# A change to a kernel

A Trainium2 kernel in raw Bass. Each change is traced through the code before it is run; then its result is given, and at the end why.

## The inputs

From the reference program:

~~~python
D_MODEL = 2048
BATCH = 1
SEQ = 256
DEPTH = 1
PLE_DIM = 256
D_MIX = D_MODEL
MLSTM_HEADS = 4
MLSTM_HEAD_DIM = (D_MIX // 2) // MLSTM_HEADS
MLSTM_WIDTH = MLSTM_HEADS * MLSTM_HEAD_DIM
MLSTM_CHUNK = 64
FOX_HEADS = 8
FOX_HEAD_DIM = (D_MIX - MLSTM_WIDTH) // FOX_HEADS
FOX_WIDTH = FOX_HEADS * FOX_HEAD_DIM
FOX_BLOCK = 128
D_FF = ((8 * D_MODEL // 3 + 255) // 256) * 256
CONV_WIDTH = 3
EPS = 1e-6
IN_SIZES = (MLSTM_WIDTH, MLSTM_WIDTH, MLSTM_WIDTH, MLSTM_WIDTH, MLSTM_HEADS, MLSTM_HEADS,
            FOX_WIDTH, FOX_WIDTH, FOX_WIDTH, FOX_HEADS)
IN_TOTAL = sum(IN_SIZES)
CHUNK = 64
LEFT_CHUNKS = 8
BAND = LEFT_CHUNKS + 1
N_HEADS = 16
HEAD_DIM = 64
ATTN_WIDTH = N_HEADS * HEAD_DIM
MAX_REL = 128
POOL_WINDOWS = (2, 4, 8, 16)
N_POOL_GROUPS = len(POOL_WINDOWS)
POOL_WIDTH = D_MODEL // 2
POOL_GROUP = POOL_WIDTH // N_POOL_GROUPS
IN_WIDTH = 3 * ATTN_WIDTH + POOL_WIDTH + 2 * D_MODEL
D_FF_2 = ((8 * D_MODEL + 3 * 256 - 1) // (3 * 256)) * 256
def setup_inputs(seed=0):
    out = dict(first_inputs(seed))
    for name, value in second_inputs(seed + 1).items():
        if name != "x":
            out[name + "_2"] = value
    return out
def setup_inputs(seed=0):
    import zlib
    import numpy as np
    out = dict(_drawn_inputs(seed))
    spreads = {}
    factors = {'mlstm_out_g': 6.953,
     'fox_q_g': 8.0,
     'fox_k_g': 8.0,
     'ffn_norm_g': 3.861,
     'conv_b': 5.473,
     'ple_norm_g': 64.0,
     'norm_mix_2': 7.353,
     'rel_bias_2': 30.205,
     'pool_scale_2': 21.942,
     'norm_ffn_2': 22.087,
     'norm_final_2': 7.413}
    for name, (base, spread) in spreads.items():
        noise = np.random.default_rng([zlib.crc32(name.encode()), seed]).standard_normal(out[name].shape)
        drawn = base * np.exp(spread * noise) if base else spread * noise
        out[name] = __import__('jax').numpy.asarray(drawn.astype(out[name].dtype))
    for name, factor in factors.items():
        out[name] = (out[name] * factor).astype(out[name].dtype)
    return out
~~~

## The kernel

This version passes the check below. Parts that the changes do not touch are left out, as marked.

~~~python
from contextlib import ExitStack
import concourse.bass as bass
from concourse import mybir
F32 = mybir.dt.float32
F32R = mybir.dt.float32r
ALU = mybir.AluOpType
ACT = mybir.ActivationFunctionType
AX = mybir.AxisListType
ds = bass.ds
P = 128
SLOTS = 4
KS = 2
# ... lines 13 to 15 left out
def sandwich_kernel(nc, A, out, bias_scratch):
    S, D = A["x"].shape[1:]
    T = S // P
    KD = D // P
    NB = D // W
    MH, FH = A["mlstm_gate_bias"].shape[1] // 2, A["fox_f_bias"].shape[1]
    MW = A["mlstm_out_g"].shape[1]
    MD = MW // MH
    FD = A["fox_q_g"].shape[1]
    FF = A["w_down"].shape[1]
    KF = FF // P
    PLE = A["p"].shape[3]
    AH, RB = A["rel_bias_2"].shape[1:]
    G = A["pool_w_2"].shape[1]
    PG = A["pool_w_2"].shape[2]
    AW = A["w_branch_a_2"].shape[1]
# ... lines 32 to 34 left out
    POOL_WINDOWS = [2 ** (g + 1) for g in range(G)]
    NG = 2 * MH + FH
    assert (S, D, MH, MD, FH, FD) == (256, 2048, 4, 256, 8, 128) and FF % W == 0 and KF % KS == 0 and NB == 4
    assert PLE == KS * P and AD == 64 and MAXREL == P and PG == 2 * P and G * PG == D // 2
    def rows(w, c0, k0, n):
        return w[k0 * P:(k0 + n) * P, ds(c0, W)].rearrange("(k p) c -> p k c", p=P)
    w_in, w_out, w_up, w_down = A["w_in"][0], A["w_out"][0], A["w_up"][0], A["w_down"][0]
    w_gate, w_proj = A["w_ple_gate"][0], A["w_ple_proj"][0]
    w_in2, w_a2, w_b2, w_out2 = A["w_in_2"][0], A["w_branch_a_2"][0], A["w_branch_b_2"][0], A["w_out_2"][0]
    w_gu2, w_dn2 = A["w_gate_up_2"][0], A["w_down_2"][0]
    FOX0 = 4 * MW + 2 * MH
    def mlstm_rows(h, which, k):
        v = w_in[k * P:(k + 1) * P, 2 * MW * which:2 * MW * (which + 1)]
        return v.rearrange("p (j h c) -> p h j c", j=2, h=MH)[:, ds(h, 1)].rearrange("p o j c -> p (o j) c")
    def fox_rows(h, k):
        v = w_in[k * P:(k + 1) * P, FOX0:FOX0 + 3 * FH * FD]
        return v.rearrange("p (j h c) -> p h j c", j=3, h=FH)[:, ds(h, 1)].rearrange("p o j c -> p (o j) c")
    def rel_rows(b, k):
# ... lines 53 to 59 stand in the diff
        "up": (FF // W, 16, 1, (FF // W,) * 4),
        "down": (NB // 2, KF, 1, (NB, NB, 1, 0)),
        "proj": (NB // 2, 2, 1, (0, 0, 0, 0)),
        "gate": (NB // 2, 16, 1, (NB, NB, 0, 0)),
        "rel": (AH // 4, 16, 2, (AH, AH, AH, AH // 2 + G)),
# ... lines 65 to 67 left out
        "down2": (NB // 2, KF, 1, (0, 0, 0, 0)),
    }
    STAGE0, PAIR0, LAND0, DMAS = {}, {}, {}, {}
    USE0 = [{}, {}, {}, {}]
    stage = pair = land = 0
    use = [0, 0, 0, 0]
    for name, (pairs, stages, dmas, uses) in PHASES.items():
        STAGE0[name], PAIR0[name], LAND0[name], DMAS[name] = stage, pair, land, dmas
        for b in range(4):
            USE0[b][name] = use[b]
# ... lines 78 to 80 left out
    T1, T2, X1, X2 = range(4)
    class Window:
        def __init__(self, phase, i, first, stages, par, width=W, pair=None):
            self.i, self.first, self.n, self.par, self.width = i, first, stages, par, width
# ... lines 85 to 90 left out
        def slot(self, j):
            return (self.first + j) % SLOTS
        def stages_to(self, j):
            return self.i * self.per + (self.stage0 + self.first + j + 1)
        def landed(self, j):
            per_turn = 16 * self.dmas
            return self.i * (per_turn * self.per // SLOTS) + (self.land0 + per_turn * ((self.first + j) // SLOTS + 1))
# ... lines 98 to 112 left out
    with ExitStack() as ctx:
        def sb(name, shape, dt=F32, where=ctx):
            return where.enter_context(nc.sbuf_tensor(name, shape, dt))
        def sem(name):
            return ctx.enter_context(nc.semaphore(name))
# ... lines 118 to 123 left out
        xt_hi = sb("xt_hi", [P, KD, S], F32R)
        xt_lo = sb("xt_lo", [P, KD, S], F32R)
        sq_out = sb("sq_out", [P, W])
        ident = sb("ident", [P, P])
        anti = sb("anti", [P, P])
        ones = sb("ones", [P, S])
        gains = sb("gains", [P, 5 * KD + 2 * (MW // P) + 2])
        convs = sb("convs", [P, 4 * KF])
# ... lines 132 to 142 left out
        g_mix, g_ffn, g_ple, g_mix2, g_ffn2 = (KD * n for n in range(5))
# ... lines 144 to 147 left out
        NGAIN = g_fk + 1
        def group(tensors, where):
            return [sb(name, shape, dt, where) for name, shape, dt in tensors]
        with ExitStack() as start:
            gain_rows, conv_rows, bias_ext = group([
# ... lines 153 to 164 left out
        with ExitStack() as second:
# ... lines 166 to 168 left out
            mt_hi, mt_lo, s_s, rqt_s, rkt_s, rp_s, rpt_s, dt_s, pw = group([
                ("mt_hi", [P, KD, S], F32R), ("mt_lo", [P, KD, S], F32R),
                ("s_s", [P, 2, T, W], F32), ("rqt_s", [P, S], F32), ("rkt_s", [P, S], F32),
                ("rp_s", [P, 2, S + P], F32), ("rpt_s", [P, 2, S + P], F32),
                ("dt_s", [P, 2, S], F32), ("pw", [P, 2, PG], F32)], second)
        (yt_hi, yt_lo, wg_raw, wg_hi, wg_lo, bias_bc, gl, lsx, crow, cols, em, diag_m, diag_f, mask_m, mask_f,
         qk_s, v_s, so_s, qt_s, kt_s, dw_s, pt_s, y_s, f_s, fqk_s, fsq_s, fqt_s, fkt_s, fg_s, fp_s, fpt_s) = group([
            ("yt_hi", [P, KD, S], F32R), ("yt_lo", [P, KD, S], F32R),
            ("wg_raw", [P, KD, NG], F32), ("wg_hi", [P, KD, NG], F32R), ("wg_lo", [P, KD, NG], F32R),
            ("bias_bc", [P, NG], F32), ("gl", [P, T, NG], F32), ("lsx", [P, 8, T, MH + FH], F32),
            ("crow", [8, 6, S], F32), ("cols", [P, T, NG], F32), ("em", [P, T, MH], F32),
            ("diag_m", [MH, MH, S], F32), ("diag_f", [FH, FH, S], F32),
# ... lines 181 to 183 left out
            ("pt_s", [P, S + P], F32), ("y_s", [P, T, MD], F32),
            ("f_s", [P, 2, T, 3 * FD], F32), ("fqk_s", [P, T, 2 * FD], F32), ("fsq_s", [P, T, 2 * FD], F32),
            ("fqt_s", [P, S], F32), ("fkt_s", [P, S], F32), ("fg_s", [P, S + P], F32),
            ("fp_s", [P, S + P], F32), ("fpt_s", [P, S + P], F32)], ctx)
        acc = [[ctx.enter_context(nc.psum_tensor(f"acc{par}{t}", [P, W], F32)) for t in range(T)] for par in range(2)]
        bank = [ctx.enter_context(nc.psum_tensor(name, [P, W], F32)) for name in ("T1", "T2", "X1", "X2")]
        raw_landed = [sem(f"raw_landed{s}") for s in range(SLOTS)]
        hi_made = sem("hi_made")
        lo_made = sem("lo_made")
        stage_used = sem("stage_used")
        acc_read = [sem(f"acc_read{par}") for par in range(2)]
        bank_read = [sem(f"bank_read{b}") for b in range(4)]
        glu_hi = sem("glu_hi")
        slot_waited = sem("slot_waited")
        x_landed = [sem(f"x_landed{n}") for n in range(NB)]
        square_done = sem("square_done")
        meansq_done = sem("meansq_done")
        meansq_eps = sem("meansq_eps")
        rstd_done = sem("rstd_done")
        res_turned = sem("res_turned")
# ... lines 204 to 217 stand in the diff
        m_turned, m_kt, m_scored, m_decay, m_weight, m_probs = (sem(n) for n in (
            "m_turned", "m_kt", "m_scored", "m_decay", "m_weight", "m_probs"))
        m_qt, m_so, m_num, m_nd, m_dmax, m_den, m_rden, m_sq, m_eps, m_rs, m_comb, m_y, m_yturned, m_yhi = (sem(n) for n in (
            "m_qt", "m_so", "m_num", "m_nd", "m_dmax", "m_den", "m_rden", "m_sq", "m_eps", "m_rs", "m_comb", "m_y",
            "m_yturned", "m_yhi"))
        f_sq, f_ss, f_eps, f_rs, f_norm, f_turned, f_qt, f_scored, f_bias, f_logit, f_max, f_nmax, f_exp, f_rinv, f_probs, \
            f_pturned, f_out, f_yhi = (sem(n) for n in (
                "f_sq", "f_ss", "f_eps", "f_rs", "f_norm", "f_turned", "f_qt", "f_scored", "f_bias", "f_logit", "f_max",
                "f_nmax", "f_exp", "f_rinv", "f_probs", "f_pturned", "f_out", "f_yhi"))
        a_turned, g_turned, conv_step, hid_act, hid_hi, hid_lo = (sem(n) for n in (
            "a_turned", "g_turned", "conv_step", "hid_act", "hid_hi", "hid_lo"))
        p_landed, p_turned, p_hi, pp_made, gated, res_done = (sem(n) for n in (
            "p_landed", "p_turned", "p_hi", "pp_made", "gated", "res_done"))
        btile_landed, btile_made, pw_landed = sem("btile_landed"), sem("btile_made"), sem("pw_landed")
        r_turned, r_qt, r_pooled, r_scored, r_max, r_nmax, r_exp, r_rinv, r_probs, r_pturned, r_out, r_yhi, \
            y_pool, y_phi, r_vused = (sem(n) for n in (
                "r_turned", "r_qt", "r_pooled", "r_scored", "r_max", "r_nmax", "r_exp", "r_rinv", "r_probs", "r_pturned",
                "r_out", "r_yhi", "y_pool", "y_phi", "r_vused"))
        b_scaled, merged_made = sem("b_scaled"), sem("merged_made")
        gfin_landed, out_made, stored = sem("gfin_landed"), sem("out_made"), sem("stored")
# ... lines 238 to 243 left out
        def _(sp):
            for n in range(NB):
                sp.dma_start(xres[:, :, n * W:(n + 1) * W],
                             A["x"][0][:, n * W:(n + 1) * W].rearrange("(t p) c -> p t c", p=P)).then_inc(x_landed[n], 16)
# ... lines 248 to 317 left out
        def _(act):
            def hi(w, after={}):
                for j in range(w.n):
# ... lines 321 to 323 left out
                    act.activation(whi[:, s, :, 0:w.width], raw[:, s, :, 0:w.width], ACT.Copy).then_inc(hi_made, 1)
                    for piece in after.get(j, []):
                        piece()
            def square(phase, n, ready, count):
                norm = NORM[phase]
                act.wait_ge(ready, count)
                for t in range(T):
                    reached(act, square_done, T * (NB * norm + n) + t)
                    act.activation(sq_out[:], xres[:, t, n * W:(n + 1) * W], ACT.Square,
                                   accum_out=sumsq[:, norm, t, n:n + 1]).then_inc(square_done, 1)
            def split(phase, n, dst, gain):
                r = RES0[phase] + n
                for kk in range(4):
                    act.wait_ge(res_turned, 2 * r + 1 + kk // 2)
                    k = 4 * n + kk
# ... lines 339 to 374 stand in the diff
                act.wait_ge(stage_used, w.end())
                act.activation(qk_s[:, 0, :], acc[0][0][:], ACT.Copy, scale=rstd[:, 0, 0:1]).then_inc(acc_read[0], 1)
            def m_copy_qt(h):
                act.wait_ge(m_turned, 2 * h + 1)
                act.activation(qt_s[:, :, :].rearrange("p a b -> p (a b)"), bank[T1][:], ACT.Copy).then_inc(bank_read[T1], 1)
            def m_exp(h):
                act.wait_ge(bank_read[X2], USE0[X2]["mlstm"] + h + 1)
                act.activation(dw_s[:, 0:S], dw_s[:, 0:S], ACT.Exp, bias=cols[:, 0, ds(h, 1)]).then_inc(m_weight, 1)
                act.activation(dw_s[:, S:S + P], dw_s[:, S:S + P], ACT.Exp, bias=cols[:, 1, ds(h, 1)]).then_inc(m_weight, 1)
# ... lines 384 to 392 left out
                    act.activation(sq_out[:, 0:MD], bank[T1][:, t * MD:(t + 1) * MD], ACT.Square,
                                   scale=M_RDEN[:, t:t + 1], accum_out=M_MS[:, t:t + 1]).then_inc(m_sq, 1)
            def m_split(h):
                act.wait_ge(m_yturned, h + 1)
# ... lines 397 to 414 stand in the diff
                act.wait_ge(stage_used, w.end())
                act.activation(f_s[:, w.par, 0, :], acc[w.par][0][:, 0:3 * FD], ACT.Copy,
                               scale=rstd[:, 0, 0:1]).then_inc(acc_read[w.par], 1)
            def f_copy_qt(b):
                act.wait_ge(f_turned, b + 1)
                act.activation(fqt_s[:], bank[T1][:, 0:S], ACT.Copy, scale=gains[:, g_fq:g_fq + 1]).then_inc(f_qt, 1)
                act.activation(fkt_s[:], bank[T1][:, S:2 * S], ACT.Copy, scale=gains[:, g_fk:g_fk + 1]).then_inc(bank_read[T1], 1)
# ... lines 422 to 426 left out
            def f_copy_pt(b):
                act.wait_ge(f_pturned, b + 1)
                act.activation(fpt_s[:], bank[T2][:, 0:S + P], ACT.Copy).then_inc(bank_read[T2], 1)
            def f_split(b):
                act.wait_ge(f_out, b + 1)
                act.activation(yt_hi[:, ds(b + MW // P, 1), :].rearrange("p o c -> p (o c)"), bank[X2][:, 0:S], ACT.Copy).then_inc(f_yhi, 1)
# ... lines 433 to 439 left out
            _, m_last = pair_windows("mlstm", MH - 1)
# ... lines 441 to 445 left out
            with act.Fori(1, FH // 2) as i:
# ... lines 447 to 470 left out
            def ffn_gelu(i):
                act.wait_ge(bank_read[T2], USE0[T2]["up"] + i + 1)
                act.activation(hid[:], hid[:], ACT.Gelu).then_inc(hid_act, 1)
            def ffn_split(i):
                act.wait_ge(bank_read[X2], USE0[X2]["up"] + i + 1)
                act.activation(ht_hi[:, ds(4 * i, 4), :], hid[:], ACT.Copy).then_inc(hid_hi, 1)
            def glu_split(i):
                for half_ in range(2):
                    act.wait_ge(a_turned, 2 * (FF // W + i) + 1 + half_)
                    act.activation(ht_hi[:, ds(4 * i + 2 * half_, 2), :].rearrange("p a b -> p (a b)"), bank[T1 + half_][:],
                                   ACT.Copy).then_inc(glu_hi, 1)
# ... lines 482 to 494 left out
            def p_split():
                act.wait_ge(p_turned, 1)
                act.activation(pt_hi[:].rearrange("p a b -> p (a b)"), bank[X1][:], ACT.Copy).then_inc(p_hi, 1)
# ... lines 498 to 505 left out
            def pp_evac(n):
                w = proj_windows()[n]
                act.wait_ge(stage_used, w.end())
                act.activation(pp[:, 0, n * W:(n + 1) * W], acc[w.par][0][:], ACT.Copy).then_inc(acc_read[w.par], 1)
# ... lines 510 to 534 left out
            def r_copy_qt(b):
                act.wait_ge(r_turned, b + 1)
                act.activation(rqt_s[:], bank[T1][:, 0:S], ACT.Copy, scale=AD ** -0.5).then_inc(r_qt, 1)
                act.activation(rkt_s[:], bank[T1][:, S:2 * S], ACT.Copy).then_inc(bank_read[T1], 1)
# ... lines 539 to 546 left out
            def r_copy_pt(b):
                act.wait_ge(r_pturned, 2 * b + 1)
                act.activation(rpt_s[:, 0, :], bank[T1][:, 0:S + P], ACT.Copy).then_inc(bank_read[T1], 1)
            def r_split(b):
                act.wait_ge(r_out, b + 1)
                act.activation(xt_hi[:, ds(b, 1), :].rearrange("p o c -> p (o c)"), bank[X1][:, 0:S], ACT.Copy).then_inc(r_yhi, 1)
            def pool_split(g):
                act.wait_ge(y_pool, g + 1)
                for e in range(2):
                    act.activation(xt_hi[:, ds(2 * g + (AW // P + e), 1), :].rearrange("p o c -> p (o c)"), bank[X2][:, e * S:(e + 1) * S],
                                   ACT.Copy, scale=gains[:, ds(2 * g + (g_pool + e), 1)]).then_inc(y_phi, 1)
# ... lines 558 to 602 left out
            act.dma_start(gfin[:], A["norm_final_2"].rearrange("(o c) -> o c", o=1).partition_broadcast(P).rearrange("p o c -> p (o c)")).then_inc(gfin_landed, 16)
            for n in range(1, NB):
                hi(ws[n], {3: [lambda: square("down2", n - 1, acc_read[ws[n - 1].par], 2 * ws[n - 1].block + 2)]})
            square("down2", NB - 1, acc_read[ws[-1].par], 2 * ws[-1].block + 2)
        @block.vector
        def _(dve):
            def lo(w, after={}):
                for j in range(w.n):
                    s = w.slot(j)
                    dve.wait_ge(hi_made, w.stages_to(j))
                    dve.tensor_tensor(wlo[:, s, :, 0:w.width], raw[:, s, :, 0:w.width],
                                      whi[:, s, :, 0:w.width].bitcast(F32), ALU.subtract).then_inc(lo_made, 1)
# ... lines 615 to 618 left out
            def split(phase, n, dst_hi, dst_lo, gain):
                r = RES0[phase] + n
                for kk in range(4):
                    dve.wait_ge(split_hi, 4 * r + 2 * (kk // 2) + 2)
                    k = 4 * n + kk
                    src = bank[kk // 2][:, (kk % 2) * S:(kk % 2 + 1) * S]
                    high = flat(dst_hi[:, ds(k, 1), :]).bitcast(F32)
                    low = flat(dst_lo[:, ds(k, 1), :])
                    scale = 1.0 if gain is None else gains[:, gain + k:gain + k + 1]
                    done = dve.scalar_tensor_tensor(low, src, scale, high, ALU.mult, ALU.subtract)
                    if kk % 2:
                        done.then_inc(bank_read[kk // 2], 1)
            def add(n, w):
                dve.wait_ge(stage_used, w.end())
                for t in range(T):
                    x = xres[:, t, n * W:(n + 1) * W]
                    dve.tensor_tensor(x, acc[w.par][t][:], x, ALU.add).then_inc(acc_read[w.par], 1)
            def mean(phase):
# ... lines 637 to 647 stand in the diff
                instruction.then_inc(logit_step, 1)
                dve.wait_ge(logit_step, step[0])
            FG = slice(MH, NG)
            def logits():
                dve.wait_ge(logits_made, 1)
                dve.wait_ge(rstd_done, 1)
                dve.wait_ge(bias_landed, 32)
                for t in range(T):
# ... lines 656 to 662 stand in the diff
                dve.wait_ge(logit_exp, 1)
                logit(dve.tensor_scalar(lsx[:, 3], lsx[:, 2], 2.0, None, ALU.add))
                logit(dve.reciprocal(lsx[:, 4], lsx[:, 3]))
                logit(dve.tensor_tensor(lsx[:, 5], lsx[:, 2], lsx[:, 4], ALU.mult))
                logit(dve.tensor_tensor(lsx[:, 6], lsx[:, 5], lsx[:, 5], ALU.mult))
# ... lines 668 to 673 left out
            def row_scans():
                dve.wait_ge(rows_turned, 1)
                dve.wait_ge(const_made, N_CONST)
                one = ones[0:MH, :]
                dve.tensor_tensor_scan(crow[0:MH, 0], one, bank[X1][0:MH, S:2 * S], 0.0, ALU.mult, ALU.add).then_inc(row_step, 1)
                dve.tensor_tensor_scan(crow[0:FH, 4], ones[0:FH, :], bank[X2][0:FH, 0:S], 0.0, ALU.mult, ALU.add)\
# ... lines 680 to 686 stand in the diff
                dve.tensor_scalar(crow[0:FH, 5], crow[0:FH, 4], -1.0, None, ALU.mult).then_inc(row_step, 1)
                dve.wait_ge(row_step, 4)
                dve.tensor_scalar(crow[0:MH, 2], crow[0:MH, 2], -1.0, None, ALU.mult).then_inc(row_step, 1)
            def col_copy():
                dve.wait_ge(cols_turned, 1)
                dve.tensor_copy(cols[:, :, :].rearrange("p t c -> p (t c)"), bank[X1][:, 0:T * NG]).then_inc(bank_read[X1], 1)
            def m_evac_qk(w):
                dve.wait_ge(stage_used, w.end())
                dve.tensor_scalar(qk_s[:, 1, :], acc[0][1][:], rstd[:, 0, 1:2], None, ALU.mult).then_inc(acc_read[0], 1)
# ... lines 696 to 699 left out
            def m_log_decay(h):
                dve.wait_ge(m_scored, 2 * h + 1)
                dve.tensor_tensor(dw_s[:], bank[X2][:, 0:S + P], mask_m[:], ALU.add).then_inc(bank_read[X2], 1)
# ... lines 703 to 712 left out
            def m_denominator(h):
# ... lines 714 to 717 left out
                dve.wait_ge(bank_read[T2], USE0[T2]["mlstm"] + 3 * h + 2)
# ... lines 719 to 724 left out
            def m_output(h):
# ... lines 726 to 728 left out
                for t in range(T):
                    done = dve.scalar_tensor_tensor(y_s[:, t, :], bank[T1][:, t * MD:(t + 1) * MD], M_COMB[:, t:t + 1],
                                                    so_s[:, t, :], ALU.mult, ALU.mult)
                done.then_inc(bank_read[T1], 1)
            def m_split(h):
                dve.wait_ge(m_yhi, 2 * h + 2)
                for d in range(2):
                    done = dve.scalar_tensor_tensor(
                        flat(yt_lo[:, ds(2 * h + d, 1), :]), bank[T2][:, d * S:(d + 1) * S],
                        gains[:, ds(2 * h + (g_mlstm + d), 1)],
                        flat(yt_hi[:, ds(2 * h + d, 1), :]).bitcast(F32), ALU.mult, ALU.subtract)
                done.then_inc(bank_read[T2], 1)
            def mlstm(h, first):
# ... lines 742 to 748 stand in the diff
                    after_a = {0: [lambda: m_weights(prev)], 3: [lambda: m_evac_v(prev, pb)],
                               5: [lambda: m_denominator(prev)], 7: [lambda: m_mean(prev)]}
                    after_b[0] = [lambda: m_output(prev)]
# ... lines 752 to 757 stand in the diff
            def f_evac(b, w):
                dve.wait_ge(stage_used, w.end())
                dve.tensor_scalar(f_s[:, w.par, 1, :], acc[w.par][1][:, 0:3 * FD], rstd[:, 0, 1:2], None, ALU.mult)\
                    .then_inc(acc_read[w.par], 1)
            def f_sums(b):
                dve.wait_ge(f_sq, b + 1)
                dve.tensor_reduce(F_SS, fsq_s[:].rearrange("p t (j d) -> p (t j) d", d=FD), AX.X, ALU.add).then_inc(f_ss, 1)
                dve.wait_ge(f_ss, b + 1)
                dve.tensor_scalar(F_SS, F_SS, 1.0 / FD, EPS, ALU.mult, ALU.add).then_inc(f_eps, 1)
            def f_row_bias(b):
                dve.wait_ge(f_scored, 2 * b + 1)
                dve.scalar_tensor_tensor(fg_s[:, 0:P], bank[X2][:, 0:P], cols[:, 0, ds(b + 2 * MH, 1)], mask_f[:, 0:P],
                                         ALU.add, ALU.add)
                dve.scalar_tensor_tensor(fg_s[:, P:P + S], bank[X2][:, 0:S], cols[:, 1, ds(b + 2 * MH, 1)], mask_f[:, P:P + S],
                                         ALU.add, ALU.add).then_inc(bank_read[X2], 1)
            def f_logits(b):
                dve.wait_ge(f_scored, 2 * b + 2)
                dve.wait_ge(bank_read[X2], USE0[X2]["fox"] + 2 * b + 1)
                dve.scalar_tensor_tensor(fg_s[:], bank[X1][:, 0:S + P], FD ** -0.5, fg_s[:], ALU.mult, ALU.add)\
                    .then_inc(bank_read[X1], 1)
                dve.wait_ge(bank_read[X1], USE0[X1]["fox"] + b + 1)
# ... lines 779 to 788 left out
            def f_split(b):
                dve.wait_ge(f_yhi, b + 1)
                dve.tensor_tensor(flat(yt_lo[:, ds(b + MW // P, 1), :]), bank[X2][:, 0:S],
                                  flat(yt_hi[:, ds(b + MW // P, 1), :]).bitcast(F32), ALU.subtract).then_inc(bank_read[X2], 1)
# ... lines 793 to 889 left out
            def p_split():
                dve.wait_ge(p_hi, 1)
                dve.tensor_tensor(pt_lo[:].rearrange("p a b -> p (a b)"), bank[X1][:],
                                  pt_hi[:].rearrange("p a b -> p (a b)").bitcast(F32), ALU.subtract).then_inc(bank_read[X1], 1)
# ... lines 894 to 945 left out
            def r_normalise(b, use):
                dve.wait_ge(bank_read[X2], USE0[X2]["rel"] + use + 1)
# ... lines 948 to 957 left out
            def r_split(b):
                dve.wait_ge(r_yhi, b + 1)
                dve.tensor_tensor(flat(xt_lo[:, ds(b, 1), :]), bank[X1][:, 0:S],
                                  flat(xt_hi[:, ds(b, 1), :]).bitcast(F32), ALU.subtract).then_inc(bank_read[X1], 1)
            def pool_split(g):
# ... lines 963 to 968 left out
                done.then_inc(bank_read[X2], 1)
# ... lines 970 to 1037 left out
        def _(pe):
            def free(b, phase, n):
                reached(pe, bank_read[b], USE0[b][phase] + n)
            def multiply(w, high, low, k0=0, before={}, after={}):
                reached(pe, acc_read[w.par], 2 * w.block)
                for j in range(w.n):
                    for piece in before.get(j, []):
                        piece()
                    s = w.slot(j)
                    pe.wait_ge(lo_made, w.stages_to(j))
                    for kk in range(KS):
                        k = k0 + KS * j + kk
                        for t in range(T):
                            out_ = acc[w.par][t][:, 0:w.width]
                            h_, l_ = high[:, k, t * P:(t + 1) * P], low[:, k, t * P:(t + 1) * P]
                            wh_, wl_ = whi[:, s, kk, 0:w.width], wlo[:, s, kk, 0:w.width]
                            pe.matmul(out_, h_, wh_, start=(j == 0 and kk == 0), stop=False)
                            pe.matmul(out_, h_, wl_, start=False, stop=False)
                            done = pe.matmul(out_, l_, wh_, start=False, stop=(j == w.n - 1 and kk == KS - 1))
                    done.then_inc(stage_used, 1)
                    for piece in after.get(j, []):
                        piece()
            def turn(src, phase, n, ready, count):
                if ready is not None:
                    pe.wait_ge(ready, count)
                for half_ in range(2):
                    free(half_, phase, n)
                    for kk in range(2):
                        for t in range(T):
                            c = (2 * half_ + kk) * P
                            done = pe.transpose(bank[half_][:, kk * S + t * P:kk * S + (t + 1) * P], src(t, c), ident[:])
                    done.then_inc(res_turned, 1)
            def split_ready(phase, n):
# ... lines 1071 to 1100 stand in the diff
                    done = pe.transpose(bank[X2][0:FH, t * P:(t + 1) * P], gl[:, t, 2 * MH:NG], ident[:])
# ... lines 1102 to 1108 stand in the diff
                        done = pe.transpose(bank[X1][:, t * NG + c:t * NG + c + n], crow[0:n, row, tok], ident[0:n, 0:n])
                done.then_inc(cols_turned, 1)
            def m_turn(h, w):
                pe.wait_ge(acc_read[0], 2 * w.block + 2)
                for j in range(2):
                    free(T1 + j, "mlstm", (2 + j) * h)
                    for d in range(2):
                        for t in range(T):
                            c = j * MD + d * P
                            done = pe.transpose(bank[T1 + j][:, d * S + t * P:d * S + (t + 1) * P], qk_s[:, t, c:c + P], ident[:])
                    done.then_inc(m_turned, 1)
            def m_scores(h):
                free(X2, "mlstm", h)
# ... lines 1122 to 1125 left out
                pe.matmul(bank[X2][:, 0:S], ones[0:MH, 0:P], row, start=True, stop=True)
                pe.matmul(bank[X2][:, S:S + P], ones[0:MH, 0:P], row1, start=True, stop=True).then_inc(m_scored, 1)
                pe.wait_ge(bank_read[T1], USE0[T1]["mlstm"] + 2 * h + 1)
                pe.wait_ge(bank_read[T2], USE0[T2]["mlstm"] + 3 * h + 1)
                free(X1, "mlstm", h)
# ... lines 1131 to 1135 left out
            def m_numerator(h):
                pe.wait_ge(bank_read[X1], USE0[X1]["mlstm"] + h + 1)
                pe.wait_ge(acc_read[1], 2 * (PAIR0["mlstm"] + h) + 2)
                free(T1, "mlstm", 2 * h + 1)
                free(T2, "mlstm", 3 * h + 1)
# ... lines 1141 to 1146 left out
            def m_out_turn(h):
                pe.wait_ge(bank_read[T1], USE0[T1]["mlstm"] + 2 * h + 2)
                free(T2, "mlstm", 3 * h + 2)
                for d in range(2):
                    for t in range(T):
                        done = pe.transpose(bank[T2][:, d * S + t * P:d * S + (t + 1) * P], y_s[:, t, d * P:(d + 1) * P], ident[:])
                done.then_inc(m_yturned, 1)
# ... lines 1154 to 1166 stand in the diff
                mlstm(h, False)
            def f_turn(b):
                pe.wait_ge(f_norm, b + 1)
                free(T1, "fox", b)
                for j in range(2):
                    for t in range(T):
                        done = pe.transpose(bank[T1][:, j * S + t * P:j * S + (t + 1) * P], fqk_s[:, t, j * FD:(j + 1) * FD], ident[:])
                done.then_inc(f_turned, 1)
                free(X2, "fox", 2 * b)
                pe.matmul(bank[X2][:, 0:S], ones[0:FH, 0:P], diag_f[:, ds(b, 1), :].rearrange("p o c -> p (o c)"),
                          start=True, stop=True).then_inc(f_scored, 1)
            def f_scores(b):
                pe.wait_ge(bank_read[T1], USE0[T1]["fox"] + b + 1)
                free(X1, "fox", b)
                pe.matmul(bank[X1][:, 0:P], fqt_s[:, 0:P], fkt_s[:, 0:P], start=True, stop=True)
                pe.matmul(bank[X1][:, P:P + S], fqt_s[:, P:S], fkt_s[:], start=True, stop=True).then_inc(f_scored, 1)
            def f_weights_turn(b):
                pe.wait_ge(f_probs, b + 1)
                free(T2, "fox", b)
                for n in range(3):
                    done = pe.transpose(bank[T2][:, n * P:(n + 1) * P], fp_s[:, n * P:(n + 1) * P], ident[:])
                done.then_inc(f_pturned, 1)
            def f_output(b, par):
                pe.wait_ge(bank_read[T2], USE0[T2]["fox"] + b + 1)
                free(X2, "fox", 2 * b + 1)
                pe.matmul(bank[X2][:, 0:S], f_s[:, par, 0, 2 * FD:3 * FD], fpt_s[:, 0:S], start=True, stop=False)
                pe.matmul(bank[X2][:, P:S], f_s[:, par, 1, 2 * FD:3 * FD], fpt_s[:, S:S + P], start=False, stop=True)\
# ... lines 1194 to 1201 left out
            multiply(w0, xt_hi, xt_lo, after={2: [lambda: m_numerator(MH - 1)]})
# ... lines 1203 to 1212 left out
            multiply(ws[0], yt_hi, yt_lo,
                     before={6: [lambda: pe.wait_ge(bank_read[X2], USE0[X2]["fox"] + 2 * FH - 2)],
                             7: [lambda: pe.wait_ge(bank_read[X2], USE0[X2]["fox"] + 2 * FH)]},
# ... lines 1216 to 1246 left out
            def hidden_then_down(up, down, turned, w_last, extra={}):
# ... lines 1248 to 1252 left out
                multiply(ws[0], ht_hi, ht_lo, after=ffn_tail(up, FF // W - 1),
                         before={KF // KS - 2: [lambda: pe.wait_ge(*split_)]})
# ... lines 1255 to 1268 left out
            pe.wait_ge(bank_read[X1], USE0[X1]["down"] + 1)
# ... lines 1270 to 1293 left out
            def r_scores(b, par, use):
                pe.wait_ge(bank_read[T1], USE0[T1]["rel"] + 2 * b + 1)
# ... lines 1296 to 1312 left out
            def r_output(b, par):
                pe.wait_ge(bank_read[T1], USE0[T1]["rel"] + 2 * b + 2)
                pe.wait_ge(bank_read[T2], USE0[T2]["rel"] + 2 * b + 2)
# ... lines 1316 to 1322 left out
            def pool_output(g):
                pe.wait_ge(pw_landed, g * 16 + 16)
                pe.wait_ge(bank_read[T2], USE0[T2]["rel"] + 4 * g + 3)
# ... lines 1326 to 1356 left out
            def mixers_split():
                pe.wait_ge(bank_read[X1], USE0[X1]["rel"] + 2 * last + 2)
                pe.wait_ge(bank_read[X2], USE0[X2]["rel"] + 3 * G)
# ... lines 1360 to 1369 left out
        def _(pool):
# ... lines 1371 to 1393 left out
            pool.dma_start(bias_ext[:, 0:RB], A["rel_bias_2"][0]).then_inc(ext_landed, 16)
# ... lines 1395 to 1426 left out
            pool.dma_start(p_s[:], A["p"][0, 0].rearrange("(t p) c -> p t c", p=P)).then_inc(p_landed, 16)
# ... lines 1428 to 1438 left out
            pool.wait_ge(band_set, 1 + 2 * G)
# ... lines 1440 to 1442 left out
            pool.wait_ge(band_set, 1 + 4 * G)
# ... lines 1444 to 1456 left out
            def pool_weights(g):
                pool.dma_start(pw[:], A["pool_w_2"][0, ds(g, 1)].rearrange("o (k p) e -> p (o k) e", p=P)).then_inc(pw_landed, 16)
# ... lines 1459 to 1492 left out
~~~

## The check

Each version is built for the chip and then run in the instruction-level simulator with its race detector on. The run must end, and the outputs must be finite and agree with the reference within bounds. A version can fail by a data race, a semaphore race, a deadlock, NaN or inf, wrong values, a read of memory that it has not written, or a refusal by the build. The simulator fills memory that was never written with NaN and refuses most reads of bytes that still belong to an earlier tile. The race detector takes semaphore waits and drains, with what follows from them, as order. Queue order serves between TensorE's matmuls and transposes, except in the row-tile case below; on another engine it does not order a compute instruction's write after an earlier compute instruction's read, whatever the distance. It also counts as data races, when nothing orders them, two engines on one PSUM bank and 32-partition quadrant, reads included; two matmuls from different row tiles of one tiling mode into one bank and quadrant; and two Pool instructions in which different Q7 cores both read or both write the same 16 partitions, the cores being counted from each operand's start partition. A wait on an engine's compute instruction covers its earlier compute instructions. Most reads of SBUF or PSUM bytes last written under another tensor's name are refused, padding included.

## Change 1, to the kernel above

~~~diff
--- before.py
+++ after.py
@@ -53,7 +53,7 @@
         v = w_in2[k * P:(k + 1) * P, 0:4 * AW]
         return v.rearrange("p (j b c) -> p b j c", j=4, c=P)[:, ds(b, 1)].rearrange("p o j c -> p (o j) c")
     PHASES = {
-        "init": (0, 0, 1, (NB, NB, 3, 2)),
+        "init": (0, 0, 1, (NB, NB, 4, 3)),
         "mlstm": (MH, 16, 2, (2 * MH, 3 * MH, MH, MH)),
         "fox": (FH // 2, 16, 2, (FH, FH, FH, 2 * FH)),
         "out": (NB // 2, 16, 1, (NB, NB, 0, 0)),
@@ -204,14 +204,15 @@
         split_hi = sem("split_hi")
         gains_landed, convs_landed, gate_w_landed, bias_landed = (sem(n) for n in (
             "gains_landed", "convs_landed", "gate_w_landed", "bias_landed"))
-        const_made, gain_made = sem("const_made"), sem("gain_made")
+        const_made = sem("const_made")
+        mix_gain_landed, mix_gain_turned = sem("mix_gain_landed"), sem("mix_gain_turned")
         const_cleared = sem("const_cleared")
         band_set, band_made = sem("band_set"), sem("band_made")
         N_CONST = 6
         N_LOGIT = 17
         gains_turned = sem("gains_turned")
         gate_w_hi, gate_w_lo = sem("gate_w_hi"), sem("gate_w_lo")
-        logits_made, logit_step, logit_exp = sem("logits_made"), sem("logit_step"), sem("logit_exp")
+        gates_made, logits_made, logit_step, logit_exp = sem("gates_made"), sem("logits_made"), sem("logit_step"), sem("logit_exp")
         rows_turned, row_step, cols_turned = sem("rows_turned"), sem("row_step"), sem("cols_turned")
         em_made, diag_made = sem("em_made"), sem("diag_made")
         ext_landed, ext_made, ext_stored = sem("ext_landed"), sem("ext_made"), sem("ext_stored")
@@ -339,36 +340,42 @@
                     scale = 1.0 if gain is None else gains[:, gain + k:gain + k + 1]
                     act.activation(dst[:, ds(k, 1), :].rearrange("p o c -> p (o c)"), bank[kk // 2][:, (kk % 2) * S:(kk % 2 + 1) * S], ACT.Copy,
                                    scale=scale).then_inc(split_hi, 1)
-            col = 0
-            for name, nrows in (("mix_norm_g", KD), ("ffn_norm_g", KD), ("ple_norm_g", KD), ("norm_mix_2", KD),
-                                ("norm_ffn_2", KD), ("mlstm_out_g", MW // P), ("pool_scale_2", G * PG // P),
-                                ("fox_q_g", 1), ("fox_k_g", 1)):
+            gain_params = (("mix_norm_g", KD), ("ffn_norm_g", KD), ("ple_norm_g", KD), ("norm_mix_2", KD),
+                           ("norm_ffn_2", KD), ("mlstm_out_g", MW // P), ("pool_scale_2", G * PG // P),
+                           ("fox_q_g", 1), ("fox_k_g", 1))
+            act.dma_start(gain_rows[0:KD, :], A["mix_norm_g"].rearrange("o (k p) -> (o k) p", p=P)).then_inc(mix_gain_landed, 16)
+            w_in_k = w_in.rearrange("(k p) c -> p k c", p=P)
+            act.dma_start(wg_raw[:, :, 0:2 * MH], w_in_k[:, :, 4 * MW:FOX0]).then_inc(gate_w_landed, 16)
+            act.dma_start(wg_raw[:, :, 2 * MH:NG], w_in_k[:, :, FOX0 + 3 * FH * FD:]).then_inc(gate_w_landed, 16)
+            act.wait_ge(mix_gain_turned, 1)
+            act.activation(gains[:, 0:KD], bank[X1][:, 0:KD], ACT.Copy).then_inc(bank_read[X1], 1)
+            act.wait_ge(bank_read[X1], 1)
+            col = KD
+            for name, nrows in gain_params[1:]:
                 act.dma_start(gain_rows[col:col + nrows, :], A[name].rearrange("o (k p) -> (o k) p", p=P)).then_inc(gains_landed, 16)
                 col += nrows
+            act.dma_start(bias_bc[:, 0:2 * MH], A["mlstm_gate_bias"].partition_broadcast(P).rearrange("p o c -> p (o c)")).then_inc(bias_landed, 16)
+            act.dma_start(bias_bc[:, 2 * MH:NG], A["fox_f_bias"].partition_broadcast(P).rearrange("p o c -> p (o c)")).then_inc(bias_landed, 16)
             for tap in range(3):
                 act.dma_start(conv_rows[KF * (tap % 2):KF * (tap % 2 + 1), tap // 2, :],
                               A["conv_w"][0][tap:tap + 1, :].rearrange("o (k p) -> (o k) p", p=P)).then_inc(convs_landed, 16)
             act.dma_start(conv_rows[KF:2 * KF, 1, :], A["conv_b"].rearrange("o (k p) -> (o k) p", p=P)).then_inc(convs_landed, 16)
-            w_in_k = w_in.rearrange("(k p) c -> p k c", p=P)
-            act.dma_start(wg_raw[:, :, 0:2 * MH], w_in_k[:, :, 4 * MW:FOX0]).then_inc(gate_w_landed, 16)
-            act.dma_start(wg_raw[:, :, 2 * MH:NG], w_in_k[:, :, FOX0 + 3 * FH * FD:]).then_inc(gate_w_landed, 16)
-            act.dma_start(bias_bc[:, 0:2 * MH], A["mlstm_gate_bias"].partition_broadcast(P).rearrange("p o c -> p (o c)")).then_inc(bias_landed, 16)
-            act.dma_start(bias_bc[:, 2 * MH:NG], A["fox_f_bias"].partition_broadcast(P).rearrange("p o c -> p (o c)")).then_inc(bias_landed, 16)
-            act.wait_ge(gains_turned, 1)
-            act.activation(gains[:, 0:NGAIN], bank[X1][:, 0:NGAIN], ACT.Copy).then_inc(gain_made, 1)
-            act.activation(convs[:, :], bank[X1][:, P:P + 4 * KF], ACT.Copy).then_inc(bank_read[X1], 1)
-            act.wait_ge(gain_made, 1)
-            for n in range(NB):
-                split("init", n, xt_hi, g_mix)
-            for n in range(NB):
-                square("init", n, x_landed[n], 16)
-            act.wait_ge(gate_w_landed, 32)
-            act.activation(wg_hi[:], wg_raw[:], ACT.Copy).then_inc(gate_w_hi, 1)
+            def first_square(n):
+                return lambda: square("init", n, x_landed[n], 16)
+            def first_split(n):
+                return lambda: split("init", n, xt_hi, g_mix)
+            def gate_w_split():
+                act.wait_ge(gate_w_landed, 32)
+                act.activation(wg_hi[:], wg_raw[:], ACT.Copy).then_inc(gate_w_hi, 1)
+            def gains_copy():
+                act.wait_ge(gains_turned, 1)
+                act.activation(gains[:, KD:NGAIN], bank[X1][:, KD:NGAIN], ACT.Copy)
+                act.activation(convs[:, :], bank[X1][:, P:P + 4 * KF], ACT.Copy).then_inc(bank_read[X1], 1)
             def logits_exp():
                 act.wait_ge(logit_step, 2)
                 act.activation(lsx[:, 2], lsx[:, 1], ACT.Exp, scale=-1.0).then_inc(logit_exp, 1)
             def em_exp():
-                act.wait_ge(bank_read[X1], USE0[X1]["init"] + 3)
+                act.wait_ge(bank_read[X1], USE0[X1]["init"] + 4)
                 act.activation(em[:, :, :], cols[:, :, MH:2 * MH], ACT.Exp, scale=-1.0).then_inc(em_made, 1)
             def m_evac_qk(w):
                 act.wait_ge(rstd_done, 1)
@@ -397,18 +404,22 @@
                 for d in range(2):
                     act.activation(yt_hi[:, ds(2 * h + d, 1), :].rearrange("p o c -> p (o c)"), bank[T2][:, d * S:(d + 1) * S], ACT.Copy,
                                    scale=gains[:, ds(2 * h + (g_mlstm + d), 1)]).then_inc(m_yhi, 1)
-            def mlstm(h, first, early={}):
+            def mlstm(h, first, early={}, early_b={}):
                 a, b = pair_windows("mlstm", h)
                 prev = None if first else h - 1
                 after_a = dict(early)
-                after_b = {3: [lambda: m_evac_qk(a)], 5: [lambda: m_copy_qt(h)], 7: [lambda: m_exp(h)]}
+                after_b = {**early_b, ** {3: [lambda: m_evac_qk(a)], 5: [lambda: m_copy_qt(h)], 7: [lambda: m_exp(h)]}}
                 if not first:
                     pa, pb = pair_windows("mlstm", prev)
                     after_a = {3: [lambda: m_gate(prev, pb)], 6: [lambda: m_squares(prev)]}
                     after_b[2] = [lambda: m_split(prev)]
                 hi(a, after_a)
                 hi(b, after_b)
-            mlstm(0, True, {2: [logits_exp], 7: [em_exp]})
+            first_split(0)()
+            mlstm(0, True, {0: [first_split(1)], 1: [first_split(2), gate_w_split], 2: [first_split(3)],
+                            3: [first_square(0), first_square(1)], 4: [first_square(2), first_square(3)],
+                            7: [gains_copy]},
+                  {1: [logits_exp], 6: [em_exp]})
             with act.Fori(1, MH) as h:
                 mlstm(h, False)
             def f_evac(b, w):
@@ -637,11 +648,14 @@
                 norm = NORM[phase]
                 dve.wait_ge(square_done, T * NB * (norm + 1))
                 dve.tensor_reduce(meansq[:, norm, :], sumsq[:, norm, :, :], AX.X, ALU.add).then_inc(meansq_done, 1)
-            for n in range(NB):
-                split("init", n, xt_hi, xt_lo, g_mix)
-            mean("init")
-            dve.wait_ge(gate_w_hi, 1)
-            dve.tensor_tensor(wg_lo[:], wg_raw[:], wg_hi[:].bitcast(F32), ALU.subtract).then_inc(gate_w_lo, 1)
+            def first_split(n):
+                return lambda: split("init", n, xt_hi, xt_lo, g_mix)
+            def gate_w_split():
+                dve.wait_ge(gate_w_hi, 1)
+                dve.tensor_tensor(wg_lo[:], wg_raw[:], wg_hi[:].bitcast(F32), ALU.subtract).then_inc(gate_w_lo, 1)
+            def gate_copy():
+                dve.wait_ge(gates_made, 1)
+                dve.tensor_copy(y_s[0:NG, 0, 0:S], bank[X2][0:NG, 0:S]).then_inc(bank_read[X2], 1)
             step = [0]
             def logit(instruction):
                 step[0] += 1
@@ -656,7 +670,7 @@
                     done = dve.scalar_tensor_tensor(gl[:, t, :], bank[X2][:, NG * t:NG * (t + 1)], rstd[:, 0, t:t + 1],
                                                     bias_bc[:], ALU.mult, ALU.add)
                 done.then_inc(bank_read[X2], 1)
-                dve.wait_ge(bank_read[X2], 1)
+                dve.wait_ge(bank_read[X2], 2)
                 logit(dve.tensor_scalar(lsx[:, 0], gl[:, :, FG], -1.0, None, ALU.mult))
                 logit(dve.tensor_tensor(lsx[:, 1], lsx[:, 0], gl[:, :, FG], ALU.max))
             def log_sigmoid():
@@ -680,7 +694,7 @@
                     .then_inc(bank_read[X2], 1)
                 dve.wait_ge(row_step, 1)
                 dve.tensor_tensor(crow[0:MH, 1], bank[X1][0:MH, 0:S], crow[0:MH, 0], ALU.subtract).then_inc(bank_read[X1], 1)
-                dve.wait_ge(bank_read[X1], 2)
+                dve.wait_ge(bank_read[X1], 3)
                 dve.tensor_tensor_scan(crow[0:MH, 2], one, crow[0:MH, 1], 0.0, ALU.mult, ALU.max).then_inc(row_step, 1)
                 dve.wait_ge(row_step, 2)
                 dve.tensor_tensor(crow[0:MH, 3], crow[0:MH, 2], crow[0:MH, 0], ALU.add).then_inc(row_step, 1)
@@ -742,7 +756,12 @@
                 a, b = pair_windows("mlstm", h)
                 after_b = {3: [lambda: m_evac_qk(a)], 5: [lambda: m_copy_kt(h)], 7: [lambda: m_log_decay(h)]}
                 if first:
-                    after_a = {1: [logits], 2: [log_sigmoid], 4: [row_scans], 6: [col_copy]}
+                    after_a = {0: [first_split(1)], 1: [first_split(2), gate_w_split], 2: [first_split(3)],
+                               5: [lambda: mean("init")], 7: [gate_copy]}
+                    after_b[0] = [logits]
+                    after_b[1] = [log_sigmoid]
+                    after_b[2] = [row_scans]
+                    after_b[5].append(col_copy)
                 else:
                     prev = h - 1
                     pa, pb = pair_windows("mlstm", prev)
@@ -752,6 +771,7 @@
                     after_b[2] = [lambda: m_split(prev)]
                 lo(a, after_a)
                 lo(b, after_b)
+            first_split(0)()
             mlstm(0, True)
             with dve.Fori(1, MH) as h:
                 mlstm(h, False)
@@ -1071,30 +1091,37 @@
                 return lambda: pe.wait_ge(bank_read[T2], USE0[T2][phase] + n + 1)
             def of_x(n):
                 return lambda t, c: xres[:, t, n * W + c:n * W + c + P]
+            def first_turn(n):
+                return lambda: turn(of_x(n), "init", n, x_landed[n], 16)
             pe.wait_ge(const_made, N_CONST)
-            pe.wait_ge(gains_landed, 16 * 9)
-            pe.transpose(bank[X1][:, 0:NGAIN], gain_rows[0:NGAIN, :], ident[0:NGAIN, 0:NGAIN])
-            pe.wait_ge(convs_landed, 16 * 4)
-            for r in range(2):
-                done = pe.transpose(bank[X1][:, P + r * 2 * KF:P + (r + 1) * 2 * KF], conv_rows[:, r, :],
-                                    ident[0:2 * KF, 0:2 * KF])
-            done.then_inc(gains_turned, 1)
-            for n in range(NB):
-                turn(of_x(n), "init", n, x_landed[n], 16)
-            split_ready("init", NB - 1)()
-            pe.wait_ge(gate_w_lo, 1)
-            for t in range(T):
+            pe.wait_ge(mix_gain_landed, 16)
+            pe.transpose(bank[X1][:, 0:KD], gain_rows[0:KD, :], ident[0:KD, 0:KD]).then_inc(mix_gain_turned, 1)
+            def gains_turn():
+                pe.wait_ge(gains_landed, 16 * 8)
+                pe.wait_ge(convs_landed, 16 * 4)
+                free(X1, "init", 1)
+                pe.transpose(bank[X1][:, 0:NGAIN], gain_rows[0:NGAIN, :], ident[0:NGAIN, 0:NGAIN])
+                for r in range(2):
+                    done = pe.transpose(bank[X1][:, P + r * 2 * KF:P + (r + 1) * 2 * KF], conv_rows[:, r, :],
+                                        ident[0:2 * KF, 0:2 * KF])
+                done.then_inc(gains_turned, 1)
+            def gate_products():
+                pe.wait_ge(gate_w_lo, 1)
                 for k in range(KD):
-                    h_, l_ = xt_hi[:, k, t * P:(t + 1) * P], xt_lo[:, k, t * P:(t + 1) * P]
-                    out_ = bank[X2][:, t * NG:(t + 1) * NG]
-                    pe.matmul(out_, h_, wg_hi[:, k, :], start=(k == 0), stop=False)
-                    pe.matmul(out_, h_, wg_lo[:, k, :], start=False, stop=False)
-                    done = pe.matmul(out_, l_, wg_hi[:, k, :], start=False, stop=(k == KD - 1))
-            done.then_inc(logits_made, 1)
+                    out_ = bank[X2][0:NG, 0:S]
+                    pe.matmul(out_, wg_hi[:, k, :], xt_hi[:, k, :], start=(k == 0), stop=False)
+                    pe.matmul(out_, wg_lo[:, k, :], xt_hi[:, k, :], start=False, stop=False)
+                    done = pe.matmul(out_, wg_hi[:, k, :], xt_lo[:, k, :], start=False, stop=(k == KD - 1))
+                done.then_inc(gates_made, 1)
+            def gates_turn():
+                free(X2, "init", 1)
+                for t in range(T):
+                    done = pe.transpose(bank[X2][:, t * NG:(t + 1) * NG], y_s[0:NG, 0, t * P:(t + 1) * P], ident[0:NG, 0:NG])
+                done.then_inc(logits_made, 1)
             def rows_turn():
                 pe.wait_ge(logit_step, N_LOGIT)
-                free(X1, "init", 1)
-                free(X2, "init", 1)
+                free(X1, "init", 2)
+                free(X2, "init", 2)
                 for t in range(T):
                     pe.transpose(bank[X1][0:MH, t * P:(t + 1) * P], gl[:, t, 0:MH], ident[:])
                     pe.transpose(bank[X1][0:MH, S + t * P:S + (t + 1) * P], gl[:, t, MH:2 * MH], ident[:])
@@ -1102,7 +1129,7 @@
                 done.then_inc(rows_turned, 1)
             def cols_turn():
                 pe.wait_ge(row_step, 5)
-                free(X1, "init", 2)
+                free(X1, "init", 3)
                 for t in range(T):
                     tok = slice(t * P, (t + 1) * P)
                     for row, n, c in ((1, MH, 0), (3, MH, MH), (4, FH, 2 * MH)):
@@ -1154,13 +1181,18 @@
             def mlstm(h, first):
                 a, b = pair_windows("mlstm", h)
                 after_b = {2: [lambda: m_turn(h, a)], 4: [lambda: m_scores(h)]}
+                before = {}
                 if first:
-                    after_a = {2: [rows_turn], 4: [cols_turn]}
+                    before = {0: [first_turn(0), first_turn(1)], 2: [first_turn(2)], 4: [first_turn(3)],
+                              6: [split_ready("init", NB - 1), gate_products, gains_turn]}
+                    after_a = {7: [gates_turn]}
+                    after_b[0] = [rows_turn]
+                    after_b[2].append(cols_turn)
                 else:
                     prev = h - 1
                     after_a = {2: [lambda: m_numerator(prev)]}
                     after_b[0] = [lambda: m_out_turn(prev)]
-                multiply(a, xt_hi, xt_lo, after=after_a)
+                multiply(a, xt_hi, xt_lo, before=before, after=after_a)
                 multiply(b, xt_hi, xt_lo, after=after_b)
             mlstm(0, True)
             with pe.Fori(1, MH) as h:
~~~

### Trace

1. Hunks in order.
- PHASES "init": uses of X1 go 3 to 4, of X2 2 to 3; every later USE0 moves with them.
- Semaphores: gain_made removed; mix_gain_landed, mix_gain_turned and gates_made added.
- ACT setup: mix_norm_g is loaded first and copied to gains[:, 0:KD] from X1. The other gains, biases and convs load later. The straight-line splits, squares and wg_hi become closures; em_exp waits for X1 init + 4.
- ACT mlstm: first_split(0) before; split 1, 2, 3 after stages 0, 1, 2 of window a; squares after 3 and 4; gains_copy after 7; logits_exp and em_exp in window b.
- DVE: the same splits after stages 0, 1, 2; mean after 5; gate_copy (X2 to y_s) after 7; logits, log_sigmoid, row_scans, col_copy in window b. Constants on bank_read[X2] and bank_read[X1] go up by one.
- PE: the turns become `before` pieces of window a: 0: turns 0 and 1; 2: turn 2; 4: turn 3; 6: split_ready, gate_products, gains_turn. gates_turn runs after a7, rows_turn after b0, cols_turn after b2.
- PE gate products now go to X2[0:NG, 0:S] with wg as the stationary operand, and are transposed back from y_s.

2. Counts on X1. Drains: the mix gain copy (1), the convs copy (2), row_scans' subtract (3), col_copy (4). The frees are `free(X1, "init", 1)`, `free(X1, "init", 2)` and `free(X1, "init", 3)`, and DVE waits for 3 after its subtract. These agree with the table's 4. X2: gate_copy (1), logits (2), scan (3); the frees are 1 and 2, and DVE waits for 2 after logits. These agree with 3.

3. Removed gain_made. Do the reads of gains as a scale still follow the copy? ACT has `act.wait_ge(bank_read[X1], 1)` after its own copy. DVE's split waits for split_hi, incremented by later ACT instructions, and such a wait covers the copy. Ordered.

4. Do the interleaved matmuls read xt only after it is written? Stage j reads k = 2j and 2j+1; split n writes k = 4n to 4n+3.
- Stages 0 and 1 need split 0. turn(1) in before[0] waits for bank_read[T1] and bank_read[T2] >= 1, which DVE raises as split 0 ends.
- Stages 2 and 3 need split 1; turn(2) waits for both at 2.
- Stages 4 and 5 need split 2; turn(3) waits for both at 3.
- Stages 6 and 7 need split 3; split_ready waits for T2 at 4, DVE's last low write.
ACT's high writes precede DVE's through split_hi. The data order holds, if the machine gets that far.

5. Does the schedule move? On every engine stage j is one step: ACT issues hi(j) and then its after[j]; DVE waits for hi_made, issues lo(j), then its after[j]; PE runs before[j], waits `pe.wait_ge(lo_made, w.stages_to(j))`, then multiplies. For window a of head 0, "init" adds no stages, so stages_to(j) = j + 1. res_turned reaches 2 after turn 0, 4 after turn 1, 6 after turn 2, 8 after turn 3.

First trip. ACT split(0) waits for res_turned 1 and 2. PE's before[0] runs turn(0) without needing lo_made. DVE split(0) follows, raises T1 and T2 to 1, and turn(1) runs. ACT issues hi(0), DVE lo(0), PE multiplies stage 0. ACT split(1) waits for 3 and 4, already given. This moves.

Stage 1. ACT hi(1), then split(2), which waits for res_turned 5. PE needs lo_made 2 for stage 1; hi(1) was issued before split(2), and DVE's lo(1) also comes before its split(2). PE multiplies stage 1, enters before[2], finds T1 and T2 at 2 after split(1), and runs turn(2). res_turned is 6, so split(2) completes on ACT and DVE. gate_w_split waits only for the weight DMAs on ACT and for gate_w_hi on DVE. This moves too.

Stage 2. ACT issues hi(2), giving hi_made = 3, then after[2] = first_split(3). With r = 3 and kk = 0 it executes `act.wait_ge(res_turned, 2 * r + 1 + kk // 2)`, a wait for 7. Who gives 7? Only the first half of turn(3), which PE has in `4: [first_turn(3)]`. PE runs stage 2 on lo_made 3, then has no piece before stage 3 and waits for lo_made >= 4.

6. Can lo_made reach 4 without split(3)? DVE's loop increments lo_made at lo(3) after `dve.wait_ge(hi_made, w.stages_to(j))`, here 4. DVE is itself in its after[2] piece first_split(3), waiting for split_hi 4 * 3 + 2 = 14, which ACT has not given. ACT's fourth hi_made comes from hi(3), which its program places after the pieces of stage 2. The cycle is: ACT waits for res_turned 7 from PE; PE sits before stage 3 waiting for lo_made 4 from DVE; DVE waits for split_hi 14 from ACT, and lo(3) would need hi_made 4 from ACT as well.

Might an omitted line break it? The lines left out inside hi's loop come before its activation, and both the activation and the pieces are printed after them. PE's multiply and turn are printed whole. No other printed instruction raises res_turned before the later phases. RES0 is not printed; "init" is the first phase to turn residual blocks, and the old code used the same expression for it, so its base is 0. A nonzero base would stop split(0) instead.

Could PE reorder? The Trainium skill's TensorE page allows only the pulling ahead of weight loads; a transpose behind a blocked wait does not pass it. So each engine stays at its wait whatever the DMA timing.

7. Remaining places, briefly. The gate products use a [128, 16] stationary operand and a [128, 256] moving one, giving 16 partitions by 256 fp32, 1 KiB, inside one bank. gate_copy is a PSUM-to-SBUF copy on DVE, which is legal. The transposes back take 16 partitions with ident[0:16, 0:16], and free(X2, "init", 1) orders them after the copy that writes y_s. y_s rows 0 to 15, columns 0 to 255, are written before they are read.

In window b, PE's rows_turn after b0 waits for 17 logit steps. DVE reaches log_sigmoid after lo(b1), whose slot needs only stage a5 used; ACT's logits_exp stands after hi(b1). That part would not block. gains_turn before a6 needs X1 at 1, already given.

8. Weighing. No race, bad operand or unwritten read was found among the instructions up to the stop. The three-engine cycle at stage 3 of the first mLSTM window is met on every schedule: split(3) stands one stage too early for a turn placed before stage 4. The forecast is that the run stops there in a deadlock.

Verdict before the run: it deadlocks (chance of passing: 3 in 100).

### Result

The version deadlocked.

~~~text
DeadlockException: Deadlock detected!
simulate(): machine quiescent with 52 timeline(s) still parked — deadlock:
  core 0 I-15047: parked on SemWait { wait: SyncWait { sync_type: semaphore, id: 120, ant_name: Some("meansq_done"), wait_mode: sem_ge_imm, wait_value: Some(1), wait_reg: None }, receive_overhead_ns: 35 }
  core 0 I-2501: parked on SemWait { wait: SyncWait { sync_type: semaphore, id: 123, ant_name: Some("res_turned"), wait_mode: sem_ge_imm, wait_value: Some(7), wait_reg: None }, receive_overhead_ns: 8 }
  core 0 I-5040: parked on SemWait { wait: SyncWait { sync_type: semaphore, id: 124, ant_name: Some("split_hi"), wait_mode: sem_ge_imm, wait_value: Some(14), wait_reg: None }, receive_overhead_ns: 7 }
[cut]
~~~

## Trying a fix

Steps 5 and 6 already found this. I-2501 is ACT's split 3 waiting for `res_turned` 7, and I-5040 is DVE's waiting for `split_hi` 14. `4: [first_turn(3)]` puts the turn behind `lo_made` 4. The `meansq_done` wait follows, since `mean` comes later; the message is cut.

~~~diff
--- before.py
+++ after.py
@@ -1184,5 +1184,5 @@
                 before = {}
                 if first:
-                    before = {0: [first_turn(0), first_turn(1)], 2: [first_turn(2)], 4: [first_turn(3)],
+                    before = {0: [first_turn(0), first_turn(1)], 2: [first_turn(2)], 3: [first_turn(3)],
                               6: [split_ready("init", NB - 1), gate_products, gains_turn]}
                     after_a = {7: [gates_turn]}
~~~

Before stage 3, turn 3 needs only T1 and T2 at 3. DVE's split 2 supplies those after stage 1, once turn 2 has run. Then `res_turned` reaches 8, both splits finish, and hi(3) and lo(3) follow. Stages 4 and 5 still come after split 2, and no count changes. The window-b waits and the X1 and X2 counts appear consistent; the risk is a second fault there or in left-out lines, which the stop hid. Chance of passing: 88 in 100.

The patched version passed the check.

The pass confirms that the cycle was the only fault the check finds; nothing was run on a chip. The patch cures it and keeps the interleaving, but stage 3's matmuls now stand behind turn 3. Moving split 3 to `after[3]` on both ACT and DVE would be another place to mend. The forecast's "needs only T1 and T2 at 3" is inexact: `turn` also waits for x_landed[3] at 16.

## Why change 1 failed

The rule comes from the code: each engine runs its stream in order, and a piece in `after[j]` stands before the work of stage j+1, so the turn it needs must stand on PE ahead of the wait for that stage. Before the change all turns and splits stood ahead of the first window, with no stage wait between them. A chip would hang as well, as the code's semaphore waits form the cycle.

The trace in hindsight. The verdict before the run was right, and steps 5 and 6 decided it.

Step 6 set the base of RES0 for "init" to 0 without its printed line; the parked value on res_turned agrees with that base. The same step relied on the printed order of hi around its omitted lines. The pass of the patched version, with only the turn moved, settles the doubts of steps 2, 4 and 7 for the checker: the use counts, the order of the xt reads, and the gate products with their transposes back.

To carry over. When straight-line setup is interleaved into staged loops on several engines, check that each piece's producer stands ahead of its engine's wait for the first stage that the piece's consumers hold back. Here the turn had to precede PE's wait for stage 3, because its splits stood after stage 2.
